# A change to a kernel

A Trainium2 kernel in raw Bass. Each change is traced through the code before it is run; then its result is given, and at the end why.

## The inputs

From the reference program:

~~~python
D_MODEL = 1024
BATCH = 1
SEQ = 256
DEPTH = 2
N_MIXERS = 4
D_FF = 2816
EPS = 1e-6
S5_GROUP = 16
S5_GROUPS = D_MODEL // S5_GROUP
S5_STATE = 64
DT_MIN = 1e-3
DT_MAX = 1e-1
CONV_W = 31
GM_CHUNK = 128
GM_E = 2 * D_MODEL
GM_HEADS = 8
HEAD_DIM = 64
AT_HEADS = D_MODEL // HEAD_DIM
PATTERNS = ((128, 1), (512, 4), (2048, 16))
N_PATTERNS = len(PATTERNS)
BLOCK = 128
NUM_BUCKETS = 32
MAX_DISTANCE = 2048
N_A_LAYERS = DEPTH // 2
N_B_LAYERS = DEPTH - N_A_LAYERS
ALPHA = (2.0 * DEPTH) ** 0.25
BETA = (8.0 * DEPTH) ** -0.25
LN_EPS = 1e-5
NEG_INF = -1e30
RET_HEADS = 4
RET_QK_DIM = D_MODEL // RET_HEADS
RET_V_DIM = 2 * D_MODEL // RET_HEADS
RET_CHUNK = 128
RET_IN = 2 * RET_HEADS * RET_QK_DIM + 2 * RET_HEADS * RET_V_DIM
NSA_HEADS = 16
NSA_GROUPS = 4
NSA_REP = NSA_HEADS // NSA_GROUPS
NSA_HEAD_DIM = D_MODEL // NSA_HEADS
N_BRANCH = 3
CMP_STRIDE = 16
CMP_LEN = 2 * CMP_STRIDE
CMP_HIDDEN = 256
SLC_BLOCK = 64
SLC_TOPK = 16
WINDOW = 512
Q_BLOCK = 128
PEER_HEADS = 8
def setup_inputs(seed=0):
    out = dict(first_inputs(seed))
    for name, value in second_inputs(seed + 1).items():
        if name != "x":
            out[name + "_2"] = value
    return out
def setup_inputs(seed=0):
    import zlib
    import numpy as np
    out = dict(_drawn_inputs(seed))
    spreads = {}
    factors = {'s5_a_re': 200.0,
     's5_b_glu': 8.0,
     'cv_b_in': 6.198,
     'cv_dw_b': 3.854,
     'cv_ln_b': 6.541,
     'cv_b_out': 4.499,
     'ada_b_2': 3.247,
     'kv_ada_b_2': 29.218,
     'cmp_pe_2': 8.0,
     'cmp_b1_2': 64.0,
     's5_a_im': 15.884,
     's5_log_dt': 15.933,
     's5_b_re': 23.762,
     's5_b_im': 24.406,
     's5_c_re': 23.658,
     's5_c_im': 24.693}
    for name, (base, spread) in spreads.items():
        noise = np.random.default_rng([zlib.crc32(name.encode()), seed]).standard_normal(out[name].shape)
        drawn = base * np.exp(spread * noise) if base else spread * noise
        out[name] = jnp.asarray(drawn.astype(out[name].dtype))
    for name, factor in factors.items():
        out[name] = (out[name] * factor).astype(out[name].dtype)
    return out
~~~

## The kernel

This version passes the check below. Parts that the changes do not touch are left out, as marked.

~~~python
from contextlib import ExitStack, contextmanager
import numpy as np
import concourse.bass as bass
from concourse import mybir
ALU = mybir.AluOpType
ACT = mybir.ActivationFunctionType
AX = mybir.AxisListType
F32 = mybir.dt.float32
F32R = mybir.dt.float32r
U32 = mybir.dt.uint32
I32 = mybir.dt.int32
P = 128
D = 1024
KC = D // P
T = 256
TT = T // P
FF = 2816
TILE = 1024
RING = 4
HALVES = 4
HALF = TILE // 2
EPS = 1e-6
# ... lines 23 to 26 left out
ST = D // GH * STATE // P
# ... lines 28 to 30 left out
NH = NG * NR
CS, CL, CHID = 16, 32, 256
NCMP = T // CS - 1
# ... lines 34 to 39 stand in the diff
MOD_AT = 10240
MOD_FFN01, MOD_FFN10, MOD_FFN11 = (0, 5, 14336), (5, 5, 19456), (10, 4, 16384)
COLS = {}
_at = 0
for _name, _n in (("norm_pre", 6 * KC), ("s5_d", KC), ("s5_b_glu", KC), ("cv_b_in", 2 * KC), ("cv_dw", TAPS * KC),
# ... lines 45 to 48 left out
ROWS = {}
for _i, _name in enumerate(["post00", "post01", "post02", "post10", "post11", "post12", "cv_b_out"]
                           + [f"ln_{a}{l}{j}" for l in range(2) for j in range(2) for a in "gb"]):
    ROWS[_name] = _i
class Kernel:
    pass
class Ring:
    def __init__(self, k, total):
        self.k, self.total = k, total
        self.landed = [k.nc.alloc_semaphore(f"landed{j}") for j in range(RING)]
        self.hi_done = k.nc.alloc_semaphore("hi_done")
# ... lines 60 to 66 stand in the diff
        return first
    def part(self, n, half, lo):
        return self.k.parts[:, (2 * n + half) % HALVES, lo, :]
    def raw(self, n, half):
        return self.k.ring[:, n % RING, half * HALF:(half + 1) * HALF]
    def wait_split(self, pe, n, half, i=0):
        pe.wait_ge(self.lo_done, 2 * n + half + 1 + 2 * RING * i)
    def wait_used(self, eng, n, more=0):
        eng.wait_ge(self.used, 2 * n + 2 + 2 * more)
    def split_hi(self, act, n, i=0):
        act.wait_ge(self.landed[n % RING], 16 * (n // RING + 1) + 16 * i)
        for half in range(2):
            if not known(i) or n >= 2:
                act.wait_ge(self.used, 2 * n + half - HALVES + 1 + 2 * RING * i)
            act.activation(self.part(n, half, 0), self.raw(n, half), ACT.Copy).then_inc(self.hi_done, 1)
    def split_lo(self, v, n, i=0):
        for half in range(2):
            v.wait_ge(self.hi_done, 2 * n + half + 1 + 2 * RING * i)
            v.tensor_tensor(self.part(n, half, 1), self.raw(n, half), self.part(n, half, 0).bitcast(F32),
                            ALU.subtract).then_inc(self.lo_done, 1)
    def lo_parts(self, eng, first, begin, end):
        if begin:
            eng.wait_ge(self.lo_done, 2 * (first + begin))
# ... lines 90 to 96 stand in the diff
        end = min(self.total, self.next + RING)
        n = self.issued
        def load(n, i=0):
            if not known(i) or n >= RING:
                sp.wait_ge(self.lo_done, 2 * (n - RING) + 2 + 2 * RING * i)
            sp.dma_start(self.k.ring[:, n % RING, :], self.k.dram["wts"][n + i * RING]).then_inc(self.landed[n % RING], 16)
# ... lines 103 to 105 left out
        turns = (end - n) // RING
        if turns > 1:
            with sp.Fori(0, turns) as i:
                for j in range(RING):
                    load(n + j, i)
            n += turns * RING
        while n < end:
# ... lines 113 to 120 stand in the diff
    k.stages += 1
    sems = {n: nc.alloc_semaphore(f"{n}_{k.stages}") for n in names.split()}
    with nc.Block(no_gpsimd_drain=True) as block:
        yield sems, block
    nc.clear_and_free_semaphores(list(sems.values()))
    nc.all_engine_barrier()
class Steps:
    def __init__(self, eng, sem):
        self.eng, self.sem, self.n = eng, sem, 0
    def done(self, ins):
        ins.then_inc(self.sem, 1)
        self.n += 1
    def wait(self):
        self.eng.wait_ge(self.sem, self.n)
    def link(self, ins):
        self.done(ins)
        self.wait()
def known(v):
    return isinstance(v, int)
# ... lines 140 to 147 left out
        first = full * unroll
    else:
        first = unroll
    for f in range(first, n):
        body(f, f % unroll, f // unroll)
def col(k, name, i):
    at = COLS[name]
    return k.cols[:, at + i:at + i + 1] if known(i) else k.cols[:, bass.ds(i + at, 1)]
def bc(ap, shape):
    return ap.broadcast_to(shape)
def to_columns(k, rms=None, mod=None):
    with stage(k, "squared eps_in rooted scaled normed turned dve hi") as (s, block):
        @block.sync
        def _(sp):
            k.w.stream(sp)
        @block.scalar
        def _(act):
            if rms is not None:
                for tt in range(TT):
                    act.activation(k.tmp[:, tt, :], k.x[:, tt, :], ACT.Square, scale=1.0 / 32,
                                   accum_out=k.stat[:, tt:tt + 1]).then_inc(s["squared"], 1)
                    act.wait_ge(s["eps_in"], tt + 1)
                    act.activation(k.stat[:, 4 + tt:5 + tt], k.stat[:, 2 + tt:3 + tt], ACT.Sqrt).then_inc(s["rooted"], 1)
            for kp in range(4):
                act.wait_ge(s["turned"], kp + 1)
                for kc in (2 * kp, 2 * kp + 1):
                    at = (kc % 2) * T
                    scale = col(k, "norm_pre", rms * KC + kc) if rms is not None else 1.0
                    act.activation(k.hT[:, 0, kc, :], k.ps[:, 4 + kp, at:at + T], ACT.Copy, scale=scale).then_inc(s["hi"], 1)
        @block.gpsimd
        def _(pool):
            if mod is not None:
                pool.wait_ge(s["scaled"], 1)
                pool.tensor_tensor(k.tmp[:, 0, :], k.tmp[:, 0, :], mod[1], ALU.add).then_inc(s["normed"], 1)
# ... lines 182 to 218 left out
        def _(sp):
            k.w.stream(sp)
        @block.tensor
        def _(pe):
            for c2 in range(KC // 2):
                for c in (2 * c2, 2 * c2 + 1):
                    for tt in range(TT):
                        at = (c % 2) * T + tt * P
                        last = pe.transpose(k.ps[:, 4 + c2, at:at + P], src[:, tt, c * P:(c + 1) * P], k.ident[:, :])
                last.then_inc(s["turned"], 1)
        two = lambda ap: ap.rearrange("p (c t) -> p c t", c=2)
        @block.scalar
        def _(act):
            for c2 in range(KC // 2):
                act.wait_ge(s["turned"], c2 + 1)
                act.activation(k.hT[:, 0, 2 * c2:2 * c2 + 2, :], two(k.ps[:, 4 + c2, :]), ACT.Copy).then_inc(s["hi"], 1)
        @block.vector
        def _(v):
            for c2 in range(KC // 2):
                v.wait_ge(s["hi"], c2 + 1)
                v.tensor_tensor(k.hT[:, 1, 2 * c2:2 * c2 + 2, :], two(k.ps[:, 4 + c2, :]),
                                k.hT[:, 0, 2 * c2:2 * c2 + 2, :].bitcast(F32), ALU.subtract)
def split_columns(k, src, n=KC):
    with stage(k, "hi") as (s, block):
        dst = [part(k, p, n, src.shape[2]) for p in range(2)]
        @block.sync
        def _(sp):
            k.w.stream(sp)
        @block.scalar
        def _(act):
            for h in range(2):
                c = slice(h * n // 2, (h + 1) * n // 2)
                act.activation(dst[0][:, c], src[:, c], ACT.Copy).then_inc(s["hi"], 1)
        @block.vector
        def _(v):
            for h in range(2):
                c = slice(h * n // 2, (h + 1) * n // 2)
                v.wait_ge(s["hi"], h + 1)
                v.tensor_tensor(dst[1][:, c], src[:, c], dst[0][:, c].bitcast(F32), ALU.subtract)
# ... lines 258 to 261 left out
        last = pe.matmul(out, a(x), b(y), start=start and x + y == 0, stop=stop and x == 1)
    return last
def residual_rms(k, row, coef, bias_row=None):
    with stage(k, "g_in b_in squared eps_in rooted dve biased") as (s, block):
        @block.sync
        def _(sp):
            sp.dma_start(k.row[:, 0, :], k.dram["rows"][ROWS[row]]).then_inc(s["g_in"], 16)
            if bias_row:
                sp.dma_start(k.row[:, 1, :], k.dram["rows"][ROWS[bias_row]]).then_inc(s["b_in"], 16)
            k.w.stream(sp)
        def y(b):
            if bias_row:
                return k.tmp[:, b // 2, (b % 2) * 512:(b % 2 + 1) * 512]
            return k.ps[:, b, :]
# ... lines 276 to 312 left out
def residual_ln(k, gate, ln_g, ln_b, early=()):
    with stage(k, "g_in b_in rooted eps_in centred gained dve") as (s, block):
        @block.sync
        def _(sp):
            sp.dma_start(k.row[:, 0, :], k.dram["rows"][ROWS[ln_g]]).then_inc(s["g_in"], 16)
            sp.dma_start(k.row[:, 1, :], k.dram["rows"][ROWS[ln_b]]).then_inc(s["b_in"], 16)
            k.w.stream(sp, early)
        @block.scalar
        def _(act):
            for tt in range(TT):
                act.wait_ge(s["eps_in"], tt + 1)
                act.activation(k.stat[:, 34 + tt:35 + tt], k.stat[:, 32 + tt:33 + tt], ACT.Sqrt).then_inc(s["rooted"], 1)
        @block.gpsimd
        def _(pool):
            pool.wait_ge(s["centred"], 1)
            pool.wait_ge(s["g_in"], 16)
            pool.wait_ge(s["b_in"], 16)
            pool.tensor_tensor(k.x[:, 0, :], k.x[:, 0, :], k.row[:, 0, :], ALU.mult).then_inc(s["gained"], 1)
            pool.wait_ge(s["gained"], 1)
            pool.tensor_tensor(k.x[:, 0, :], k.x[:, 0, :], k.row[:, 1, :], ALU.add)
        @block.vector
        def _(v):
            st = Steps(v, s["dve"])
            stats = lambda tt: k.stat[:, 12 * tt:12 * tt + 12]
            mean = lambda tt: k.stat[:, 24 + 2 * tt:25 + 2 * tt]
            def gated(tt):
# ... lines 339 to 349 left out
            def centre(tt):
                v.wait_ge(s["rooted"], tt + 1)
                st.link(v.reciprocal(k.stat[:, 36 + tt:37 + tt], k.stat[:, 34 + tt:35 + tt]))
                v.tensor_scalar(k.x[:, tt, :], k.x[:, tt, :], mean(tt), k.stat[:, 36 + tt:37 + tt],
                                ALU.subtract, ALU.mult).then_inc(s["centred"], 1)
# ... lines 355 to 362 left out
            v.wait_ge(s["g_in"], 16)
            v.wait_ge(s["b_in"], 16)
# ... lines 365 to 371 stand in the diff
            act_first(act)
# ... lines 373 to 392 stand in the diff
def row_product(k, pe, n, out, lhsT, start, stop, i=0):
    for half in range(2):
        k.w.wait_split(pe, n, half, i)
# ... lines 396 to 404 stand in the diff
        @block.tensor
        def _(pe):
# ... lines 407 to 425 stand in the diff
                g, kc = f // KC, f % KC
                if g >= 2 and kc == 0:
                    pe.wait_ge(s["stored"], 4 * (g - 1))
                row_product(k, pe, first + f, lambda tt, half: k.ps[:, 4 * (g % 2) + 2 * tt + half, :],
                            lambda lo, tt: k.hT[:, lo, kc, tt * P:(tt + 1) * P],
                            start and kc == 0, stop and kc == KC - 1)
        def after(act, f):
            if f % KC == KC - 1:
                g = f // KC
                k.w.wait_used(act, first + f)
# ... lines 436 to 442 stand in the diff
        self.k, self.row, self.rows, self.n = k, first_row, rows, KC * rows
        self.acc = [k.big[:, at + D * r:at + D * r + D] for r in range(rows)]
        self.issued = self.summed = 0
    def tile(self, m):
        at = MOD_AT + D * (m % MOD_BUFS)
        return self.k.big[:, at:at + D]
    def load(self, act, s):
# ... lines 450 to 453 left out
        if m % KC == 0:
            act.dma_start(self.acc[m // KC], self.k.dram["mod_bias"][self.row + m // KC]).then_inc(s["mod_bias"], 16)
        if m >= MOD_BUFS:
            act.wait_ge(s["mod_used"], m - MOD_BUFS + 1)
        act.dma_start(self.tile(m), self.k.dram["mod_wts"][self.row * KC + m]).then_inc(s[f"mod_landed{m % MOD_BUFS}"], 16)
    def add(self, v, s):
# ... lines 460 to 463 left out
        kc, acc = m % KC, self.acc[m // KC]
# ... lines 465 to 484 left out
class ModRows:
    def __init__(self, k, parts, kept, banks, s):
        self.k, self.kept, self.banks, self.s = k, kept, banks, s
        self.rows = [(p.row + r, p.acc[r]) for p in parts for r in range(p.rows)]
# ... lines 489 to 509 left out
class HeldUps:
    def __init__(self, k, n, func, dst, bank, s):
        self.k, self.n, self.func, self.dst, self.bank, self.s = k, n, func, dst, bank, s
        self.first = k.w.take(n)
    def tensor(self, pe):
        def item(f, j, i):
# ... lines 516 to 531 left out
def held_downs(k, items, src):
    first = k.w.take(items)
    with stage(k, "gated_hi gated") as (s, block):
        @block.sync
        def _(sp):
            k.w.stream(sp)
        @block.tensor
        def _(pe):
            def item(f, j, i):
                pe.wait_ge(s["gated"], f + 1)
                row_product(k, pe, first + j, lambda tt, half: k.ps[:, 2 * tt + half, :],
                            lambda lo, tt: k.gatedT[:, j % 2, lo, tt * P:(tt + 1) * P], known(f) and f == 0, False, i)
            rounds(pe, items, RING, item)
        @block.scalar
        def _(act):
            def item(f, j, i):
                k.w.split_hi(act, first + j, i)
            rounds(act, items, RING, item)
        @block.vector
        def _(v):
            def item(f, j, i):
                k.w.split_lo(v, first + j, i)
            rounds(v, items, RING, item)
        @block.gpsimd
        def _(pool):
            def item(f, j):
# ... lines 558 to 560 left out
                pool.tensor_tensor(k.gatedT[:, j % 2, 0, :], a, bc(k.iota[:, 0:1], [P, T]), ALU.subtract).then_inc(s["gated_hi"], 1)
                pool.wait_ge(s["gated_hi"], f + 1)
                pool.tensor_tensor(k.gatedT[:, j % 2, 1, :], a, k.gatedT[:, j % 2, 0, :].bitcast(F32),
                                   ALU.subtract).then_inc(s["gated"], 1)
            for f in range(items):
# ... lines 566 to 581 stand in the diff
        def _(pe):
            def up(f, bank, n, i):
# ... lines 584 to 590 stand in the diff
                            lambda lo, tt: k.gatedT[:, buf, lo, tt * P:(tt + 1) * P], start, stop, turns(i))
            def both(g, j, i):
                n = steady + j * per
                up(g + 2, (j + 2) % 4, n, i)
                down(g, j % 2, n + ups, i, start=start and known(g) and g == 0)
            up(0, 0, first, 0)
            up(1, 1, first + ups, 0)
# ... lines 598 to 609 stand in the diff
            post(0, 0)
            for g in range(items - 2):
                post(g + 1, (g + 1) % BODY)
# ... lines 613 to 620 stand in the diff
                post(g + 1, j + 1)
                for u in range(per):
                    split(eng, steady + j * per + u, turns(i))
            rounds(eng, items - 2, BODY, one)
            post(items - 1, items - 1)
# ... lines 626 to 628 left out
        def _(act):
            def item(f, j):
                if known(f) and f == 0:
                    k.w.wait_used(act, first + ups - 1)
                elif known(f) and f == 1:
                    k.w.wait_used(act, first + 2 * ups - 1)
                else:
                    k.w.wait_used(act, steady + ups - 1 - 2 * per, f * per)
                if not known(f) or f >= 2:
# ... lines 638 to 655 stand in the diff
                pool.wait_ge(s["multiplied"], f + 1)
                if not known(f) or f >= 2:
                    k.w.wait_used(pool, steady + per - 1 - 2 * per, f * per)
                pool.tensor_tensor(k.gatedT[:, j % 2, 0, :], k.acted[:, j % 2, :], bc(k.iota[:, 0:1], [P, T]),
                                   ALU.subtract).then_inc(s["gated_hi"], 1)
                pool.wait_ge(s["gated_hi"], f + 1)
                pool.tensor_tensor(k.gatedT[:, j % 2, 1, :], k.acted[:, j % 2, :], k.gatedT[:, j % 2, 0, :].bitcast(F32),
                                   ALU.subtract).then_inc(s["gated"], 1)
# ... lines 664 to 673 stand in the diff
    return k.big[:, 26624:26624 + 40 * ST].rearrange("p (n s) -> p n s", s=ST)
class ScanTables:
    sems = "bc_in dt_exp mag_exp red sines zeroed table"
    def __init__(self, k):
        big = k.big
# ... lines 679 to 689 left out
    def scalar(self, act, n, s):
        par = self.par
        if n == 0:
            for m, dst in enumerate(self.bc_in):
                act.dma_start(dst, self.k.dram["s5_bc"][m]).then_inc(s["bc_in"], 16)
# ... lines 695 to 709 left out
    def work(self, v, s):
        k, par, cosT, sinT, prod, bx, cx = self.k, self.par, self.cosT, self.sinT, self.prod, self.bx, self.cx
        st = Steps(v, s["table"])
        q = lambda n: par[:, n, :]
        tt = lambda o, a, b, op: st.link(v.tensor_tensor(q(o), q(a), q(b), op))
# ... lines 715 to 774 left out
        for n in range(8):
# ... lines 776 to 779 left out
            for r in range(many):
                rows = slice(r * ST // many, (r + 1) * ST // many)
                cb, sb = (bc(q(a)[:, rows].unsqueeze(2), [P, ST // many, m]) for a in (pc, psn))
# ... lines 783 to 813 left out
def s5(k):
    big = k.big
    uT = big[:, 0:2048].rearrange("p (c t) -> p c t", c=KC)
# ... lines 817 to 824 left out
    at, bt, zin = (big[:, 22528 + 512 * n:23040 + 512 * n] for n in range(3))
    z2 = [k.tmp[:, 0, 512 * n:512 * n + 512] for n in range(2)]
# ... lines 827 to 834 stand in the diff
            k.w.stream(sp)
        @block.tensor
        def _(pe):
            for n in range(2):
                for c in range(KC):
                    last = pe.transpose(k.ps[:, 2 * n + c // 4, (c % 4) * P:(c % 4 + 1) * P],
                                        bx[n][:, 4 * c:4 * c + 4, :].rearrange("p s h -> p (s h)"), k.ident[:, :])
                last.then_inc(s["turned"], 1)
        @block.vector
        def _(v):
            for n in range(2):
                v.wait_ge(s["turned"], n + 1)
                v.tensor_copy(bT[n], k.ps[:, 2 * n:2 * n + 2, :].rearrange("p b (c m) -> p (b c) m", m=P))
    with stage(k, "bu_ready bu_read dve zed by_cos by_sin back_re back_im y_ready y_read gel") as (s, block):
        @block.sync
        def _(sp):
            k.w.stream(sp)
        @block.tensor
        def _(pe):
            def bu(t):
                c, j = t // 4, t % 4
                rows = slice(32 * j, 32 * j + 32)
# ... lines 857 to 881 left out
        def _(v):
# ... lines 883 to 890 left out
            for t in range(ST):
                v.wait_ge(s["bu_ready"], t + 1)
                cb, sb = (bc(x[:, t, :].unsqueeze(1), [P, 2, T]) for x in (cosT, sinT))
# ... lines 894 to 915 left out
        def _(pool):
            for t in range(ST):
# ... lines 918 to 928 left out
                pool.tensor_tensor(st2[u][:, 0:T], ga[u][:, 0:T], gb[u][:, T:2 * T], ALU.subtract).then_inc(s["back_re"], 1)
                pool.tensor_tensor(st2[u][:, T:2 * T], ga[u][:, T:2 * T], gb[u][:, 0:T], ALU.add).then_inc(s["back_im"], 1)
        @block.scalar
        def _(act):
            for c in range(KC):
                act.wait_ge(s["y_ready"], 4 * c + 4)
                act.activation(yT[:, c, :], uT[:, c, :], ACT.Copy, scale=col(k, "s5_d", c)).then_inc(s["gel"], 1)
                act.wait_ge(s["gel"], c + 1)
                act.activation(cy[:, c, :], k.ps[:, c % 2, 0:T], ACT.Copy).then_inc(s["y_read"], 1)
    with stage(k, "sum") as (s, block):
        @block.vector
        def _(v):
            v.tensor_tensor(yT, yT, cy, ALU.add).then_inc(s["sum"], 1)
        @block.scalar
        def _(act):
            act.wait_ge(s["sum"], 1)
            act.activation(yT, yT, ACT.Gelu_apprx_tanh)
    split_columns(k, yT)
    project_columns(k, KC, lambda act, f, ps: act.activation(uT[:, f, :], ps, ACT.Sigmoid, bias=col(k, "s5_b_glu", f)))
    with stage(k, "gated") as (s, block):
        @block.vector
# ... lines 950 to 957 stand in the diff
    L = PAD + T
    a = big[:, 0:2048].rearrange("p (c t) -> p c t", c=KC)
    g = big[:, 2048:4096].rearrange("p (c t) -> p c t", c=KC)
    zp = big[:, 4096:4096 + KC * L].rearrange("p (c t) -> p c t", c=KC)
    z = big[:, 8192:10240].rearrange("p (c t) -> p c t", c=KC)
    sq = big[:, 10240:12288].rearrange("p (c t) -> p c t", c=KC)
# ... lines 964 to 973 stand in the diff
        def _(sp):
            k.w.stream(sp)
        @block.vector
        def _(v):
# ... lines 978 to 991 left out
            mean = bc(k.ps[:, 4, 0:T].unsqueeze(1), [P, KC, T])
            v.tensor_tensor(z, z, mean, ALU.subtract).then_inc(s["centred"], 1)
# ... lines 994 to 997 left out
            v.wait_ge(s["rooted"], 1)
# ... lines 999 to 1012 left out
        def _(act):
            mod.scalar(act)
            act.wait_ge(s["dve"], 4)
            act.activation(sd, sd, ACT.Sqrt).then_inc(s["rooted"], 1)
            act.wait_ge(s["normed"], 1)
# ... lines 1018 to 1025 stand in the diff
    big = k.big
    view = lambda at, c, n: big[:, at:at + c * n].rearrange("p (c t) -> p c t", c=c)
    raw = view(0, 16, T)
# ... lines 1029 to 1034 left out
    half = view(22528, 8, T)
    prob = view(24576, 2, 384)
    to_columns(k, mod=(mod_row(k, 1), mod_row(k, 0)))
# ... lines 1038 to 1045 left out
    with stage(k, "dve scored decayed summed eps_in rooted done_ scaled " + MOD_SEMS) as (s, block):
        mod = ModRows(k, mods, k.tmp[0:1, 0, :], (6,), s)
        @block.sync
        def _(sp):
            k.w.stream(sp)
        @block.vector
        def _(v):
# ... lines 1053 to 1057 left out
            cb, sb = (bc(rope[:, n, :].unsqueeze(1), [P, 8, T]) for n in range(2))
# ... lines 1059 to 1094 left out
        def _(act):
            mod.scalar(act)
            for h in range(RH):
                act.wait_ge(s["eps_in"], h + 1)
                act.activation(k.stat[:, 34:36], k.stat[:, 32:34], ACT.Sqrt).then_inc(s["rooted"], 1)
# ... lines 1100 to 1128 left out
        project_rows(k, start=h == 0, stop=h == 1)
    residual_ln(k, mod_row(k, 2), "ln_g00", "ln_b00")
def peer(k, layer, sc, sh):
    big = k.big
# ... lines 1133 to 1146 left out
    W = big.rearrange("p (i t) -> p i t", i=PK)
# ... lines 1148 to 1150 left out
    to_columns(k, mod=(sc, sh))
# ... lines 1152 to 1154 left out
        beside = HeldUps(k, HELD, func, W[:, PK - HELD:, :], 6, s)
        @block.sync
        def _(sp):
            k.w.stream(sp)
        @block.gpsimd
        def _(pool):
            beside.lo_parts(pool, 0, HELD_POOL)
# ... lines 1162 to 1245 left out
    groups = T // 4
# ... lines 1247 to 1254 left out
        def _(sp):
            k.w.stream(sp)
# ... lines 1257 to 1331 left out
    big = k.big
# ... lines 1333 to 1340 left out
    to_columns(k, mod=(mod(1), mod(0)))
# ... lines 1342 to 1347 left out
    first = k.w.take(4)
    with stage(k, "blocked") as (s, block):
        @block.sync
        def _(sp):
            k.w.stream(sp)
# ... lines 1353 to 1369 left out
        def _(v):
            for c in range(2):
                for m in range(16):
                    v.tensor_scalar(blk[:, c, m, :].rearrange("p (g n) -> p g n", g=NG),
                                    kvs[:, 4 * c:4 * c + 4, 2 * m:2 * m + CS * (NCMP - 1) + 1:CS],
                                    col(k, "cmp_pe", 16 * c + m), None, ALU.add).then_inc(s["blocked"], 1)
    split_columns(k, blk.rearrange("p c m n -> p (c m) n"), 32)
    first = k.w.take(8)
# ... lines 1378 to 1380 left out
        def _(sp):
            sp.dma_start(w2k, k.dram["cmp_w2k"]).then_inc(s["w2_in"], 16)
            sp.dma_start(w2v, k.dram["cmp_w2v"]).then_inc(s["w2_in"], 16)
            k.w.stream(sp)
# ... lines 1385 to 1443 left out
def nsa(k):
    big = k.big
# ... lines 1446 to 1458 left out
    to_columns(k, mod=(mod_row(k, 1), mod_row(k, 0)))
    project_columns(k, KC, lambda act, f, ps: act.activation(qT[:, f, :], ps, ACT.Copy, scale=float(HD) ** -0.5),
                    [(mask, k.dram["mask"]), (cmask, k.dram["cmask"])])
    first = k.w.take(1)
    with stage(k, "") as (s, block):
        @block.sync
        def _(sp):
            k.w.stream(sp)
# ... lines 1467 to 1481 left out
    for qt in range(TT):
# ... lines 1483 to 1488 left out
            def _(sp):
                k.w.stream(sp)
# ... lines 1491 to 1525 left out
            def _(act):
                act.wait_ge(s["maxed"], 1)
                act.activation(cs[:, :, 0:NCMP], cs[:, :, 0:NCMP], ACT.Exp).then_inc(s["exped"], 1)
        with stage(k, "scored dve minned exped weighed turned back summed stored") as (s, block):
            @block.sync
            def _(sp):
                k.w.stream(sp)
# ... lines 1533 to 1597 left out
            def _(act):
                for h in range(NH + 5):
                    if h < NH:
# ... lines 1601 to 1603 left out
                        for b in range(2):
                            act.activation(pr[:, h % 2, b * nk:(b + 1) * nk], sm[:, h % 2, b * nk:(b + 1) * nk], ACT.Exp,
                                           bias=small[:, h % 2, 2 + b:3 + b],
                                           accum_out=small[:, h % 2, 4 + b:5 + b]).then_inc(s["exped"], 1)
# ... lines 1608 to 1612 left out
                    if h >= 5 and h % 2 == 1:
                        act.wait_ge(s["summed"], h - 3)
                        act.activation(oT[:, (h - 5) // 2, qs], k.ps[:, ((h - 5) // 2) % 2, 0:P], ACT.Copy).then_inc(s["stored"], 1)
# ... lines 1616 to 1618 left out
def build(nc, dram, out, total):
    with ExitStack() as ctx:
        def sb(name, shape, dt=F32):
            return ctx.enter_context(nc.sbuf_tensor(name, shape, dt))
        k = Kernel()
        k.nc, k.stages, k.dram = nc, 0, dram
        k.ring = sb("ring", [P, RING, TILE])
        k.x = sb("x", [P, TT, D])
        k.hT = sb("hT", [P, 2, KC, T], F32R)
        k.parts = sb("parts", [P, HALVES, 2, HALF], F32R)
        k.tmp = sb("tmp", [P, TT, D])
        k.big_t = sb("big", [P, PK * T])
        k.big = k.big_t[:, :]
        k.g2 = sb("g2", [P, D])
        k.cols = sb("cols", [P, NCOLS])
        k.ident = sb("ident", [P, P])
        k.iota = sb("iota", [P, P])
        k.acted = sb("acted", [P, 2, T])
        k.gatedT = sb("gatedT", [P, 2, 2, T], F32R)
        k.pickT = sb("pickT", [P, 3, T])
# ... lines 1639 to 1644 stand in the diff
        k.mod_rows = nc.dram_tensor("mod_rows", (14, D), F32).ap()
        k.kT = k.big[:, 16384:18432].rearrange("p (c t) -> p c t", c=8)
        k.val = k.big[:, 15360:16384].rearrange("p (c n) -> p c n", c=TT)
        k.kcT = k.big[:, 15104:15164]
        k.vc = k.big[:, 14848:15104]
        with stage(k, "in_ par_in") as (s, block):
            @block.scalar
            def _(act):
                par = s5_par(k)
                for n in (A_RE, A_IM, DT):
                    act.dma_start(par[:, n, :], dram["s5_par"][n]).then_inc(s["par_in"], 16)
                act.wait_ge(s["in_"], 64)
                act.activation(k.c_act[:, :], k.cols[:, COLS["c"]:COLS["c"] + KC], ACT.Silu)
                act.wait_ge(s["par_in"], 48)
# ... lines 1659 to 1664 stand in the diff
                sp.dma_start(k.cols[:, :], k.dram["cols_in"]).then_inc(s["in_"], 16)
                sp.dma_start(k.ident[:, :], k.dram["ident_in"]).then_inc(s["in_"], 16)
                sp.dma_start(k.iota[:, :], k.dram["iota_in"]).then_inc(s["in_"], 16)
                k.w.stream(sp)
                sp.wait_ge(s["in_"], 64)
        def mod_dst(j):
# ... lines 1671 to 1680 stand in the diff
            lambda: (peer(k, 1, mod_row(k, 4), mod_row(k, 3)), residual_ln(k, k.g2, "ln_g11", "ln_b11")),
        ]
# ... lines 1683 to 1686 left out
            def _(sp):
                sp.dma_start(out.rearrange("(a p) n -> p a n", p=P), k.x[:, :, :]).then_inc(s["out_done"], 16)
                sp.wait_ge(s["out_done"], 16)
# ... lines 1690 to 1700 left out
def lay_out(a):
# ... lines 1702 to 1743 left out
    parts = [cols(a["norm_pre"]), cols(a["s5_d"]), cols(a["s5_b_glu"]), cols(a["cv_b_in"]), cols(a["cv_dw"]),
             cols(a["cv_dw_b"]), cols(a["cv_ln_g"]), cols(a["cv_ln_b"]), cols(a["c_2"]), cols(a["cmp_b1_2"]),
             cols(a["cmp_pe_2"])]
    rows = [a["norm_post"].reshape(6, D), a["cv_b_out"].reshape(1, D)]
# ... lines 1748 to 1750 left out
    rows = np.concatenate(rows)
# ... lines 1752 to 1785 left out
    dram = {n: nc.dram_tensor(n, v.shape, mybir.dt.from_np(v.dtype), kind="ExternalInput").ap() for n, v in arrays.items()}
# ... lines 1787 to 1797 left out
~~~

## The check

Each version is built for the chip and then run in the instruction-level simulator with its race detector on. The run must end, and the outputs must be finite and agree with the reference within bounds. A version can fail by a data race, a semaphore race, a deadlock, NaN or inf, wrong values, a read of memory that it has not written, or a refusal by the build. The simulator fills memory that was never written with NaN and refuses most reads of bytes that still belong to an earlier tile. The race detector takes semaphore waits and drains, with what follows from them, as order. Queue order serves between TensorE's matmuls and transposes, except in the row-tile case below; on another engine it does not order a compute instruction's write after an earlier compute instruction's read, whatever the distance. It also counts as data races, when nothing orders them, two engines on one PSUM bank and 32-partition quadrant, reads included; two matmuls from different row tiles of one tiling mode into one bank and quadrant; and two Pool instructions in which different Q7 cores both read or both write the same 16 partitions, the cores being counted from each operand's start partition. A wait on an engine's compute instruction covers its earlier compute instructions. Most reads of SBUF or PSUM bytes last written under another tensor's name are refused, padding included.

## Change 1, to the kernel above

~~~diff
--- before.py
+++ after.py
@@ -34,6 +34,7 @@
 PH, PK, PTOP = 8, 128, 16
 ON_VECTOR, ON_GPSIMD, ON_SCALAR = (0, 1), (2,), (3,)
 HELD = 40
+WARM = 0
 HELD_POOL = 36
 HELD_EXP = 28
 MOD_BUFS = 4
@@ -60,7 +61,7 @@
         self.lo_done = k.nc.alloc_semaphore("lo_done")
         self.used = k.nc.alloc_semaphore("used")
         self.early = k.nc.alloc_semaphore("early")
-        self.issued = self.next = self.n_early = 0
+        self.issued = self.next = self.n_early = self.split_to = 0
     def take(self, n):
         first = self.next
         self.next += n
@@ -90,7 +91,7 @@
         def tile(f, j, i):
             self.split_lo(eng, first + begin + j, i)
         rounds(eng, end - begin, RING, tile)
-    def stream(self, sp, early=()):
+    def stream(self, sp, early=(), late=()):
         for dst, src in early:
             sp.dma_start(dst, src).then_inc(self.early, 16)
             self.n_early += 16
@@ -113,8 +114,13 @@
             load(n)
             n += 1
         self.issued = end
-        if early:
+        for dst, src in late:
+            sp.dma_start(dst, src).then_inc(self.early, 16)
+            self.n_early += 16
+        if early or late:
             sp.wait_ge(self.early, self.n_early)
+    def split_before(self, first):
+        return max(0, self.split_to - first)
 @contextmanager
 def stage(k, names):
     nc = k.nc
@@ -365,7 +371,104 @@
             v.wait_ge(s["centred"], 2)
             st.link(v.tensor_tensor(k.x[:, 1, :], k.x[:, 1, :], k.row[:, 0, :], ALU.mult))
             v.tensor_tensor(k.x[:, 1, :], k.x[:, 1, :], k.row[:, 1, :], ALU.add)
-def splitting(k, block, first, n, after=None, act_first=None):
+def row_at(k, n):
+    return k.big[:, 1024 * n:1024 * n + 1024]
+def row_loads(k, *names):
+    return [(row_at(k, n), k.dram["rows"][ROWS[name]]) for n, name in enumerate(names)]
+class Entry:
+    sems = "e_biased e_gained e_squared e_rooted e_updated e_normed e_turned e_hi e_lo e_dve"
+    def __init__(self, k, pre, post=False, coef=1.0, bias=False):
+        self.k, self.pre, self.post, self.coef, self.bias = k, pre, post, coef, bias
+    def enter(self, s, block, first, done):
+        k, post, pre = self.k, self.post, self.pre
+        mean_y, mean_x, root_y, root_x, inv_y, inv_x = (lambda tt, at=at: k.stat[:, at + tt:at + tt + 1]
+                                                        for at in (0, 2, 4, 6, 8, 10))
+        y = lambda tt: k.tmp[:, tt, :] if self.bias else k.ps[:, 2 * tt:2 * tt + 2, :].rearrange("p b n -> p (b n)")
+        junk = k.ps[:, 4:6, :].rearrange("p b n -> p (b n)")
+        yg = lambda tt: k.big[:, 2048 + 1024 * tt:3072 + 1024 * tt]
+        bank = (0, 1, 2, 2, 3, 3, 7, 7)
+        turned = lambda kc: k.ps[:, bank[kc], (kc % 2) * T:(kc % 2) * T + T]
+        banks = lambda kc: len(set(bank[:kc + 1]))
+        of_bank = lambda kc: kc + 1 if kc < 2 else kc // 2 * 2 + 2
+        @block.scalar
+        def _(act):
+            n = 0
+            def root(out, mean, src, scale, eps):
+                nonlocal n
+                act.activation(junk, src, ACT.Square, scale=1.0 / 32, accum_out=mean).then_inc(s["e_squared"], 1)
+                n += 1
+                act.wait_ge(s["e_squared"], n)
+                act.activation(out, mean, ACT.Sqrt, scale=scale, bias=eps).then_inc(s["e_rooted"], 1)
+            if post:
+                for tt in range(TT):
+                    if self.bias:
+                        act.wait_ge(s["e_biased"], 2 * tt + 2)
+                    elif tt == 1:
+                        act.wait_ge(s["e_gained"], 2)
+                    root(root_y(tt), mean_y(tt), y(tt), 1.0 / self.coef ** 2, k.eps[:, 0:1] if self.coef == 1 else k.eps[:, 1:2])
+            for tt in range(TT):
+                if post:
+                    act.wait_ge(s["e_updated"], tt + 1)
+                root(root_x(tt), mean_x(tt), k.x[:, tt, :], 1.0, k.eps[:, 0:1])
+            for n in range(done, 2):
+                k.w.split_hi(act, first + n)
+            for kc in range(KC):
+                act.wait_ge(s["e_turned"], banks(kc))
+                act.activation(k.hT[:, 0, kc, :], turned(kc), ACT.Copy, scale=col(k, "norm_pre", pre * KC + kc)).then_inc(s["e_hi"], 1)
+        @block.vector
+        def _(v):
+            st = Steps(v, s["e_dve"])
+            rooted = 0
+            half = lambda ap, h: ap[:, h * HALF:(h + 1) * HALF]
+            def gain(tt, h):
+                src = half(k.tmp[:, tt, :], h) if self.bias else k.ps[:, 2 * tt + h, :]
+                v.tensor_tensor(half(yg(tt), h), src, half(row_at(k, 0), h), ALU.mult).then_inc(s["e_gained"], 1)
+            def update(tt):
+                v.wait_ge(s["e_rooted"], tt + 1)
+                st.link(v.reciprocal(inv_y(tt), root_y(tt)))
+                v.scalar_tensor_tensor(k.x[:, tt, :], yg(tt), inv_y(tt), k.x[:, tt, :], ALU.mult,
+                                       ALU.add).then_inc(s["e_updated"], 1)
+            if post:
+                if self.bias:
+                    for tt in range(TT):
+                        for h in range(2):
+                            v.tensor_tensor(half(k.tmp[:, tt, :], h), k.ps[:, 2 * tt + h, :], half(row_at(k, 1), h),
+                                            ALU.add).then_inc(s["e_biased"], 1)
+                    v.wait_ge(s["e_biased"], 2 * TT)
+                gain(1, 0)
+                gain(1, 1)
+                v.wait_ge(s["e_squared"], 1)
+                gain(0, 0)
+                gain(0, 1)
+                v.wait_ge(s["e_gained"], 4)
+                update(0)
+                update(1)
+                rooted = TT
+                v.wait_ge(s["e_updated"], TT)
+            for tt in range(TT):
+                v.wait_ge(s["e_rooted"], rooted + tt + 1)
+                st.link(v.reciprocal(inv_x(tt), root_x(tt)))
+                v.tensor_scalar(k.tmp[:, tt, :], k.x[:, tt, :], inv_x(tt), None, ALU.mult).then_inc(s["e_normed"], 1)
+            for kc in range(KC):
+                v.wait_ge(s["e_hi"], of_bank(kc))
+                v.scalar_tensor_tensor(k.hT[:, 1, kc, :], turned(kc), col(k, "norm_pre", pre * KC + kc),
+                                       k.hT[:, 0, kc, :].bitcast(F32), ALU.mult, ALU.subtract).then_inc(s["e_lo"], 1)
+        @block.tensor
+        def _(pe):
+            warm(k, pe, WARM if post else 0, 6)
+            for tt in range(TT):
+                pe.wait_ge(s["e_normed"], tt + 1)
+                for kc in range(KC):
+                    last = pe.transpose(turned(kc)[:, tt * P:(tt + 1) * P], k.tmp[:, tt, kc * P:(kc + 1) * P], k.ident[:, :])
+                    if tt == TT - 1 and of_bank(kc) == kc + 1:
+                        last.then_inc(s["e_turned"], 1)
+def warm(k, pe, n, bank):
+    for j in range(n):
+        pe.matmul(k.ps[:, bank + j % 2, :], k.parts[:, 0, 0, 0:P], k.parts[:, 0, 0, :], start=True, stop=True)
+def splitting(k, block, first, n, after=None, act_first=None, entry=None, ahead=0):
+    done = k.w.split_before(first)
+    done_hi = max(done, 2) if entry else done
+    k.w.split_to = first + n + ahead
     @block.scalar
     def _(act):
         if act_first:
@@ -373,20 +476,32 @@
         for f in range(n):
             if after and f >= 2:
                 after(act, f - 2)
-            k.w.split_hi(act, first + f)
+            if f >= done_hi:
+                k.w.split_hi(act, first + f)
+        if ahead:
+            k.w.split_hi(act, first + n)
         if after:
             for f in range(max(n - 2, 0), n):
                 after(act, f)
+        if ahead:
+            load_root_table(k, act)
     @block.vector
     def _(v):
         def tile(f, j, i):
-            k.w.split_lo(v, first + j, i)
+            if not known(f) or f >= done:
+                k.w.split_lo(v, first + j, i)
         rounds(v, n, RING, tile)
-def column_product(k, pe, n, out, i=0):
+        if ahead:
+            k.w.split_lo(v, first + n)
+def load_root_table(k, act):
+    act.activation(k.stat[:, 39:40], k.eps[:, 0:1], ACT.Sqrt)
+def column_product(k, pe, n, out, i=0, columns=None):
     for half in range(2):
         k.w.wait_split(pe, n, half, i)
         for q in range(KC // 2):
             kc = half * (KC // 2) + q
+            if columns:
+                pe.wait_ge(columns, kc + 1)
             last = products(pe, out, lambda lo: k.w.part(n, half, lo)[:, q * P:(q + 1) * P],
                             lambda lo: k.hT[:, lo, kc, :], start=kc == 0, stop=kc == KC - 1)
         last.then_inc(k.w.used, 1)
@@ -396,9 +511,11 @@
         for tt in range(TT):
             last = products(pe, out(tt, half), lambda lo: lhsT(lo, tt), lambda lo: k.w.part(n, half, lo), start, stop)
         last.then_inc(k.w.used, 1)
-def project_columns(k, n, evacuate, early=()):
+def project_columns(k, n, evacuate, early=(), entry=None):
     first = k.w.take(n)
-    with stage(k, "stored") as (s, block):
+    with stage(k, "stored " + (entry.sems if entry else "")) as (s, block):
+        if entry:
+            entry.enter(s, block, first, k.w.split_before(first))
         @block.sync
         def _(sp):
             k.w.stream(sp, early)
@@ -407,19 +524,20 @@
             def tile(f, j, i):
                 if not known(f) or f >= 4:
                     pe.wait_ge(s["stored"], f - 3)
-                column_product(k, pe, first + j, k.ps[:, 4 + j % 4, 0:T], i)
+                column_product(k, pe, first + j, k.ps[:, 4 + j % 4, 0:T], i,
+                               s["e_lo"] if entry and known(f) and f == 0 else None)
             rounds(pe, n, RING, tile)
         def after(act, f):
             k.w.wait_used(act, first + f)
             evacuate(act, f, k.ps[:, 4 + f % 4, 0:T]).then_inc(s["stored"], 1)
-        splitting(k, block, first, n, after)
-def project_rows(k, groups=1, evacuate=None, start=True, stop=True):
+        splitting(k, block, first, n, after, entry=entry)
+def project_rows(k, groups=1, evacuate=None, start=True, stop=True, ahead=0, late=()):
     n = KC * groups
     first = k.w.take(n)
     with stage(k, "stored") as (s, block):
         @block.sync
         def _(sp):
-            k.w.stream(sp)
+            k.w.stream(sp, (), late)
         @block.tensor
         def _(pe):
             for f in range(n):
@@ -436,7 +554,7 @@
                 for tt in range(TT):
                     for half in range(2):
                         evacuate(act, g, tt, half, k.ps[:, 4 * (g % 2) + 2 * tt + half, :]).then_inc(s["stored"], 1)
-        splitting(k, block, first, n, after if evacuate else None)
+        splitting(k, block, first, n, after if evacuate else None, ahead=ahead)
 class ModAccumulation:
     sems = "mod_bias mod_used mod_landed0 mod_landed1 mod_landed2 mod_landed3"
     def __init__(self, k, first_row, rows, at):
@@ -566,16 +684,22 @@
                 item(f, f % 2)
 def mod_loads(k, dst, first, n):
     return [(dst(j), bc(k.mod_rows[first + j:first + j + 1, :], [P, D])) for j in range(n)]
-def gated_mlp(k, items, ups, func, factor, early=(), start=True, beside=None):
+def gated_mlp(k, items, ups, func, factor, early=(), start=True, beside=None, entry=None, ahead=0, late=()):
     per = ups + 1
     n_tiles = per * items
     first = k.w.take(n_tiles)
     steady = first + 2 * ups
     BODY = 4
-    with stage(k, "activated multiplied gated_hi gated " + (beside.sems if beside else "")) as (s, block):
+    done = k.w.split_before(first)
+    done_hi = max(done, 2) if entry else done
+    k.w.split_to = first + n_tiles + ahead
+    names = ["activated multiplied gated_hi gated"] + [x.sems for x in (beside, entry) if x]
+    with stage(k, " ".join(names)) as (s, block):
+        if entry:
+            entry.enter(s, block, first, done)
         @block.sync
         def _(sp):
-            k.w.stream(sp, early)
+            k.w.stream(sp, early, late)
         def turns(i):
             return i * (BODY * per // RING)
         @block.tensor
@@ -584,7 +708,8 @@
                 if not known(f) or f >= 4:
                     pe.wait_ge(s["multiplied"], f - 3)
                 for u in range(ups):
-                    column_product(k, pe, n + u, k.ps[:, 4 + bank, u * T:(u + 1) * T], turns(i))
+                    column_product(k, pe, n + u, k.ps[:, 4 + bank, u * T:(u + 1) * T], turns(i),
+                                   s["e_lo"] if entry and known(f) and f == 0 and u == 0 else None)
             def down(f, buf, n, i, start=False, stop=False):
                 pe.wait_ge(s["gated"], f + 1)
                 row_product(k, pe, n, lambda tt, half: k.ps[:, 2 * tt + half, :],
@@ -598,12 +723,13 @@
             rounds(pe, items - 2, BODY, both)
             for f in (items - 2, items - 1):
                 down(f, f % 2, first + n_tiles - items + f, 0, stop=f == items - 1)
-        def splits_beside(eng, split, post, work):
+        def splits_beside(eng, split, post, work, done):
             at = 0
             def some(n):
                 nonlocal at
                 for _ in range(n):
-                    split(eng, first + at, 0)
+                    if at >= done:
+                        split(eng, first + at, 0)
                     work(eng, at, s)
                     at += 1
             some(2 * ups)
@@ -613,8 +739,8 @@
                 some(per)
             post(items - 1, (items - 1) % BODY)
             some(2)
-        def splits(eng, split, post):
-            for n in range(2 * ups):
+        def splits(eng, split, post, done):
+            for n in range(done, 2 * ups):
                 split(eng, first + n, 0)
             post(0, 0)
             def one(g, j, i):
@@ -638,18 +764,23 @@
                     act.wait_ge(s["gated"], f - 1)
                 act.activation(k.acted[:, j % 2, :], k.ps[:, 4 + j % 4, 0:T], func).then_inc(s["activated"], 1)
             if beside:
-                splits_beside(act, k.w.split_hi, item, beside.scalar)
+                splits_beside(act, k.w.split_hi, item, beside.scalar, done_hi)
             else:
-                splits(act, k.w.split_hi, item)
+                splits(act, k.w.split_hi, item, done_hi)
+            if ahead:
+                k.w.split_hi(act, first + n_tiles)
+                load_root_table(k, act)
         @block.vector
         def _(v):
             def item(f, j):
                 v.wait_ge(s["activated"], f + 1)
                 v.tensor_tensor(k.acted[:, j % 2, :], k.acted[:, j % 2, :], factor(f, j % 4), ALU.mult).then_inc(s["multiplied"], 1)
             if beside:
-                splits_beside(v, k.w.split_lo, item, beside.vector)
+                splits_beside(v, k.w.split_lo, item, beside.vector, done)
             else:
-                splits(v, k.w.split_lo, item)
+                splits(v, k.w.split_lo, item, done)
+            if ahead:
+                k.w.split_lo(v, first + n_tiles)
         @block.gpsimd
         def _(pool):
             def item(f, j, i):
@@ -664,10 +795,9 @@
             if beside:
                 beside.gpsimd(pool, s)
             rounds(pool, items, BODY, item)
-def ffn(k, i, j, early=(), beside=None):
-    to_columns(k, rms=3 * i + 2 * j)
-    gated_mlp(k, FF // P, 2, ACT.Silu, lambda f, b: k.ps[:, 4 + b, T:2 * T], early, beside=beside)
-    residual_rms(k, f"post{i}{2 * j}", 0.5)
+def ffn(k, i, j, entry, early=(), beside=None, ahead=1):
+    gated_mlp(k, FF // P, 2, ACT.Silu, lambda f, b: k.ps[:, 4 + b, T:2 * T], early, beside=beside, entry=entry, ahead=ahead,
+              late=row_loads(k, f"post{i}{2 * j}") if ahead else ())
 (A_RE, A_IM, DT, S5_MAG, TH, RED, KQ, SINH, COS, SIN, AB_RE, AB_IM, NR_, DEN, T0, T1, T2, T3, F_RE, F_IM) = range(20)
 POW = 20
 def s5_par(k):
@@ -827,8 +957,7 @@
     st2 = [k.tmp[:, 1, 512 * n:512 * n + 512] for n in range(2)]
     ga = [k.g2[:, 0:512], k.g2[:, 512:1024]]
     gb = [big[:, 24064:24576], k.acted[:, :, :].rearrange("p b t -> p (b t)")]
-    to_columns(k, rms=1)
-    project_columns(k, KC, lambda act, f, ps: act.activation(uT[:, f, :], ps, ACT.Copy))
+    project_columns(k, KC, lambda act, f, ps: act.activation(uT[:, f, :], ps, ACT.Copy), entry=Entry(k, 1, True, 0.5))
     with stage(k, "turned") as (s, block):
         @block.sync
         def _(sp):
@@ -950,8 +1079,7 @@
         def _(v):
             v.tensor_tensor(yT, yT, uT, ALU.mult).then_inc(s["gated"], 1)
     split_columns(k, yT)
-    project_rows(k)
-    residual_rms(k, "post01", 1.0)
+    project_rows(k, ahead=1, late=row_loads(k, "post01"))
 def conv(k, mods):
     big = k.big
     PAD = TAPS - 1
@@ -964,10 +1092,10 @@
     mean_w = big[:, 12288:12416]
     sd = big[:, 12416:12672]
     rstd = big[:, 12672:12928]
-    to_columns(k, rms=4)
     both = big[:, 0:4096].rearrange("p (c t) -> p c t", c=2 * KC)
     project_columns(k, 2 * KC, lambda act, f, ps: act.activation(
-        both[:, f, :], ps, ACT.Identity if f < KC else ACT.Sigmoid, bias=col(k, "cv_b_in", f)))
+        both[:, f, :], ps, ACT.Identity if f < KC else ACT.Sigmoid, bias=col(k, "cv_b_in", f)),
+                    entry=Entry(k, 4, True, 0.5))
     with stage(k, "dve tap mean_in centred squared_ var_in rooted normed " + MOD_SEMS) as (s, block):
         mod = ModRows(k, mods, k.g2[0:1, :], (6, 2), s)
         @block.sync
@@ -1018,8 +1146,7 @@
             for f in range(KC):
                 act.activation(sq[:, f, :], z[:, f, :], ACT.Silu, scale=col(k, "cv_ln_g", f), bias=col(k, "cv_ln_b", f))
     split_columns(k, sq)
-    project_rows(k)
-    residual_rms(k, "post11", 1.0, bias_row="cv_b_out")
+    project_rows(k, ahead=1, late=row_loads(k, "post11", "cv_b_out"))
 def mod_row(k, j):
     return k.big[:, 26624 + 1024 * j:27648 + 1024 * j]
 def retention(k, mods):
@@ -1639,6 +1766,7 @@
         k.stat = sb("stat", [P, 40])
         k.c_act = sb("c_act", [P, KC])
         k.ones = sb("ones", [P, 1])
+        k.eps = sb("eps", [P, 2])
         k.ps = ctx.enter_context(nc.psum_tensor("ps", [P, 8, 512], F32))
         k.row = k.big[:, 24576:26624].rearrange("p (a n) -> p a n", a=2)
         k.w = Ring(k, total)
@@ -1659,6 +1787,8 @@
             @block.vector
             def _(v):
                 v.memset(k.ones[:, :], 1.0)
+                v.memset(k.eps[:, 0:1], EPS)
+                v.memset(k.eps[:, 1:2], 4 * EPS)
             @block.sync
             def _(sp):
                 sp.dma_start(k.x[:, :, :], k.dram["x_in"].rearrange("(a p) n -> p a n", p=P)).then_inc(s["in_"], 16)
@@ -1671,10 +1801,11 @@
             return k.g2[:, :] if j == 5 else mod_row(k, j)
         mods = [ModAccumulation(k, *rows) for rows in (MOD_FFN01, MOD_FFN10, MOD_FFN11)]
         steps = [
-            lambda: ffn(k, 0, 0, beside=ScanTables(k)), lambda: s5(k), lambda: ffn(k, 0, 1, beside=mods[0]),
-            lambda: ffn(k, 1, 0, beside=mods[1]), lambda: conv(k, mods[:2]),
-            lambda: ffn(k, 1, 1, mod_loads(k, mod_dst, 0, 6), beside=mods[2]),
-            lambda: retention(k, mods[2:]),
+            lambda: ffn(k, 0, 0, Entry(k, 0), beside=ScanTables(k)), lambda: s5(k),
+            lambda: ffn(k, 0, 1, Entry(k, 2, True), beside=mods[0]),
+            lambda: ffn(k, 1, 0, Entry(k, 3, True, 0.5), beside=mods[1]), lambda: conv(k, mods[:2]),
+            lambda: ffn(k, 1, 1, Entry(k, 5, True, bias=True), mod_loads(k, mod_dst, 0, 6), beside=mods[2], ahead=0),
+            lambda: (residual_rms(k, "post12", 0.5), retention(k, mods[2:])),
             lambda: (peer(k, 0, mod_row(k, 4), mod_row(k, 3)),
                      residual_ln(k, k.g2, "ln_g01", "ln_b01", mod_loads(k, lambda j: mod_row(k, j), 6, 2))),
             lambda: (shared_kv(k, mod_loads(k, mod_dst, 8, 6)), nsa(k)),
~~~

### Trace

1. Hunks in order.
 - `WARM = 0`. Ring gains `split_to`. `stream` gains `late` loads on `early`. `split_before` is new.
 - `row_at`/`row_loads` use big[0:1024] and big[1024:2048].
 - `Entry` fuses post-norm, residual, pre-norm and transpose into the next stage: stat 0–11, tmp, x, yg at big[2048:4096], junk in banks 4–5, turned in banks 0–3 and 7, and ten `e_` semaphores.
 - `splitting` and `gated_mlp` gain `entry` and `ahead`. `load_root_table` writes stat 39. `column_product` gains `columns`.
 - `project_columns`, `project_rows`, `ffn`, `s5` and `conv` drop `to_columns`/`residual_rms`. `eps` [P,2] is new, and the step list is rewritten.

2. Space. SBUF is nearly full, so bytes per partition are: ring 16384, x 8192, hT 16384, parts 16384, tmp 8192, big 131072, g2 4096, ident and iota 1024, acted 2048, gatedT 4096, pickT 3072, stat 160, c_act 32, ones 4. The columns come to about 396×4 = 1584, with some counts unseen. With eps at 8 the sum is 212732. The sum still fits, narrowly.

3. PSUM banks in the post path. ACT squares y(0) from banks 0,1 into 4,5 while DVE runs `gain(1, 0)` and `gain(1, 1)` on banks 2,3. DVE reads 0,1 only after `v.wait_ge(s["e_squared"], 1)`. ACT reads 2,3 only after `act.wait_ge(s["e_gained"], 2)`. The two readers never share a bank. PE transposes wait `e_normed` 1. That needs `e_rooted` 3, so both y squares are over, and DVE has already waited `e_gained` 4. Banks 0–3 are free by then; junk in 4,5 does not meet the transposes.

4. Do the turned counts match? `of_bank(kc) == kc + 1` holds for kc 0, 1, 3, 5, 7, so there are five increments. `banks(kc)` is 1,2,3,3,4,4,5,5. ACT therefore reads a bank after both of its columns and both row tiles are written. DVE waits `e_hi` 1,2,4,4,6,6,8,8, by which time ACT has left that bank. No ACT/DVE or PE collision remains.

5. First product. For f=0, `pe.wait_ge(columns, kc + 1)` reaches 8. Bank 4 takes f=0; bank 4's junk writer ACT precedes `e_hi`, hence `e_lo`. Bank 7 is written again at f=3, after `e_lo` 8. In `gated_mlp`, downs into banks 0–3 follow `gated`, which follows product 0. The printed ends of `rounds` start the remainder at `unroll` or later, and `start=start and known(g) and g == 0` already relies on a known first trip; its body is partly left out.

6. SBUF order in Entry. Normed writes tmp, which ACT's y square and DVE's gains read in the bias form. The waits `e_rooted` 3 and `e_gained` 4 stand before it. x: `update` increments `e_updated`; ACT waits tt+1, DVE waits 2. Junk and mean are rewritten only after ACT's own `e_squared` wait. Each reciprocal goes through `st.link`, so no stale [P,1] scalar is read.

7. Arithmetic. `scale=1.0 / 32` squared gives the mean over 1024. For coef 0.5, sqrt(4·mean + 4·EPS) inverts to 0.5/rms, and `k.eps[:, 1:2]` is 4·EPS; for coef 1 it is EPS. The pre indices 0–5 equal the old 3i+2j and 1, 4. Coefs run 0.5 (post00), 1 (post01), 0.5 (post02), 0.5 (post10), 1 with bias (post11), and post12 keeps `residual_rms`. Each row loaded late belongs to the following entry.

8. Can a late load overwrite the row still in use? In ffn(1,0) the entry reads post02 at big[0:1024], and the same stage loads post10 there. The late DMA is issued after loads up to tile next+3, whose wait is `lo_done` 2·next, covering the split of the stage's last own tile. On DVE that split follows the entry's gains, so the write is ordered. The end wait on the full `n_early` precedes the barrier, so the next stage reads landed bytes.

9. Ahead splits. Take ffn(0,0): tiles 0–65, with tile 66 split ahead. Its load is within next+RING. `split_hi` waits `used` 129 and 130 for its halves, i.e. tile 64, which the last downs supply. In s5 `split_before(66)` is 1, so DVE starts at tile 67, while ACT's entry splits n=1 for hi and `done_hi` is 2. Tile 68's hi waits tile 66's `used`, which needs `e_lo`; that needs only earlier ACT work. No cycle appears. Semaphore counts stay absolute, one pair per tile. A stage without `ahead` gives `split_before` 0 next. For ffn(0,0) done is 0: ACT's entry splits tiles 0,1, DVE splits lo after `e_lo`.

10. big regions. s5's `uT` overwrites row_at(0) and conv's `both` overwrites yg. ACT's evacuation waits `used`, behind PE's `e_lo` 8, behind DVE's last update. Mod tiles from 10240 and accumulators from 14336 stay clear. mod_dst starts at 26624. Does ScanTables keep tables in big[0:4096]? Its layout lines are left out. uT is at 0:2048, and whatever scratch DVE used there precedes the `lo_done` that the late load waits on, unless it belongs to the last work call. A live table at 2048:4096 cannot be excluded, nor shown.

11. Legality. PSUM writes are fp32; each DVE instruction has one PSUM tensor input. The Square spans two PSUM banks on ACT, fp32 to fp32. eps is memset in the first stage, before every `Sqrt` bias read. Two functions per engine are now registered in one block; no printed line settles the builder's handling, and no fault rests on it.

12. Weighing. No ordering, count or value fault was found in printed lines. The riskiest new access is the late row write to big[0:1024] during a stage that still reads that row; `sp.wait_ge(self.lo_done, ...)` in `load` closes it. The remaining doubt is the unseen ScanTables layout and the tight space. The forecast is a pass.

Verdict before the run: it passes the check (chance of passing: 77 in 100).

### Result

The version passed the check.

## Why change 1 passed

A near version failed with a data race:

~~~text
PsumBankConflict: PSUM bank conflict (core 0): DVE READ(ps) and the earlier Activation READ(ps) both use PSUM bank 0, partitions 0-31, and nothing orders them: the earlier instruction is Activation instruction #12 and engine DVE is only synchronized with Activation instructions through #11.
Prior Instruction I-119 : ACT Activation wait:S[e_turned_2]>=1 out=[dt.float32r@hT_set+256:[[4096, 128], [1, 256]]] in=[dt.float32@ps_set+256:[[4096, 128], [1, 256]], 0, dt.float32@cols_set+1:[[396, 128], [1, 1]], 0] func=ActivationFunctionType.Copy  update:S[e_hi_2]++1
[cut]
~~~

From that version to this one (the hunks that bear on the fault; 4 others are left out):

~~~diff
--- before.py
+++ after.py
@@ -387,5 +387,8 @@
         junk = k.ps[:, 4:6, :].rearrange("p b n -> p (b n)")
         yg = lambda tt: k.big[:, 2048 + 1024 * tt:3072 + 1024 * tt]
-        turned = lambda kc: k.ps[:, kc // 2, (kc % 2) * T:(kc % 2) * T + T]
+        bank = (0, 1, 2, 2, 3, 3, 7, 7)
+        turned = lambda kc: k.ps[:, bank[kc], (kc % 2) * T:(kc % 2) * T + T]
+        banks = lambda kc: len(set(bank[:kc + 1]))
+        of_bank = lambda kc: kc + 1 if kc < 2 else kc // 2 * 2 + 2
         @block.scalar
         def _(act):
@@ -401,4 +404,6 @@
                     if self.bias:
                         act.wait_ge(s["e_biased"], 2 * tt + 2)
+                    elif tt == 1:
+                        act.wait_ge(s["e_gained"], 2)
                     root(root_y(tt), mean_y(tt), y(tt), 1.0 / self.coef ** 2, k.eps[:, 0:1] if self.coef == 1 else k.eps[:, 1:2])
             for tt in range(TT):
@@ -406,7 +411,8 @@
                     act.wait_ge(s["e_updated"], tt + 1)
                 root(root_x(tt), mean_x(tt), k.x[:, tt, :], 1.0, k.eps[:, 0:1])
-            k.w.split_hi(act, first + 1)
+            for n in range(done, 2):
+                k.w.split_hi(act, first + n)
             for kc in range(KC):
-                act.wait_ge(s["e_turned"], kc // 2 + 1)
+                act.wait_ge(s["e_turned"], banks(kc))
                 act.activation(k.hT[:, 0, kc, :], turned(kc), ACT.Copy, scale=col(k, "norm_pre", pre * KC + kc)).then_inc(s["e_hi"], 1)
         @block.vector
@@ -430,9 +436,11 @@
                                             ALU.add).then_inc(s["e_biased"], 1)
                     v.wait_ge(s["e_biased"], 2 * TT)
+                gain(1, 0)
+                gain(1, 1)
+                v.wait_ge(s["e_squared"], 1)
                 gain(0, 0)
                 gain(0, 1)
-                gain(1, 0)
+                v.wait_ge(s["e_gained"], 4)
                 update(0)
-                gain(1, 1)
                 update(1)
                 rooted = TT
@@ -443,5 +451,5 @@
                 v.tensor_scalar(k.tmp[:, tt, :], k.x[:, tt, :], inv_x(tt), None, ALU.mult).then_inc(s["e_normed"], 1)
             for kc in range(KC):
-                v.wait_ge(s["e_hi"], kc + 1)
+                v.wait_ge(s["e_hi"], of_bank(kc))
                 v.scalar_tensor_tensor(k.hT[:, 1, kc, :], turned(kc), col(k, "norm_pre", pre * KC + kc),
                                        k.hT[:, 0, kc, :].bitcast(F32), ALU.mult, ALU.subtract).then_inc(s["e_lo"], 1)
@@ -453,5 +461,5 @@
                 for kc in range(KC):
                     last = pe.transpose(turned(kc)[:, tt * P:(tt + 1) * P], k.tmp[:, tt, kc * P:(kc + 1) * P], k.ident[:, :])
-                    if tt == TT - 1 and kc % 2 == 1:
+                    if tt == TT - 1 and of_bank(kc) == kc + 1:
                         last.then_inc(s["e_turned"], 1)
 def warm(k, pe, n, bank):
~~~

The easiest place to break is the turned columns, which ACT and DVE both read out of PSUM. The near version kept two columns per bank and let DVE read column kc after `v.wait_ge(s["e_hi"], kc + 1)`, while ACT went on to the other column of that bank. The message shows it: I-119 reads ps at element 256 and writes hT at element 256, so it is ACT's kc = 1 in bank 0. DVE is synchronized only through #11, so its read is likely kc = 0.

Now `bank = (0, 1, 2, 2, 3, 3, 7, 7)` gives columns 0 and 1 a bank each, and `v.wait_ge(s["e_hi"], of_bank(kc))` waits 1, 2, 4, 4, 6, 6, 8, 8, so ACT has left a bank before DVE enters it. PE's five increments match `banks(kc)`.

The rule comes from the check and the message: two engines on one bank and quadrant race, reads included. The Trainium skill's PSUM page agrees and measures ScalarE-read with VectorE-read as a real collision.

The gains were rearranged for the same hazard: `gain(1, 0)` and `gain(1, 1)` run first, `v.wait_ge(s["e_squared"], 1)` precedes banks 0 and 1, and ACT waits `e_gained` 2. The near version's order there was not reported by a run.

On a chip. No chip run of this version is shown, and a pass in the simulator leaves that open.

The trace in hindsight. The forecast was right. Step 4 decided it: its waits 1, 2, 4, 4, 6, 6, 8, 8 and its five increments recount correctly, and they are what the near version lacked; step 3 closes the same hazard at the gains. Step 1 has one false detail, which the forecast does not use: `project_columns` and `project_rows` never called `to_columns` or `residual_rms`; they gain `entry`, and `ahead` and `late`, while `ffn`, `s5` and `conv` drop the calls.

Step 12 ranks the late row write as riskiest, while the near version broke at the bank sharing that step 4 had closed. Step 2's column count was partly unseen; the message's stride of 396 confirms it, and 212732 bytes recounts. Step 5 leaned on the left-out start of `rounds`, step 10 on the left-out ScanTables layout, and step 11 left two functions per engine in a block open. The pass settles these for this check.

To carry over. When ScalarE and VectorE both evacuate the same PSUM tiles, count waits per bank and quadrant, not per tile: unless something else orders the two, the second reader must wait until the first has finished every tile in that bank and quadrant, even though both only read.
